# A change to a kernel

A Trainium2 kernel in raw Bass. Each change is traced through the code before it is run; then its result is given, and at the end why.

## The inputs

From the reference program:

~~~python
D_MODEL = 1024
BATCH = 1
SEQ = 256
DEPTH = 2
GMLP_GROUPS = 8
GMLP_GROUP_DIM = 64
GMLP_WIDTH = GMLP_GROUPS * GMLP_GROUP_DIM
CHUNK = 128
MLA_HEADS = 8
QK_NOPE_DIM = 64
QK_ROPE_DIM = 32
V_HEAD_DIM = 64
Q_LORA_RANK = 384
KV_LORA_RANK = 256
QK_HEAD_DIM = QK_NOPE_DIM + QK_ROPE_DIM
MLA_WIDTH = MLA_HEADS * V_HEAD_DIM
ROPE_THETA = 10000.0
Q_BLOCK = 128
IN_SPLITS = (
    GMLP_WIDTH,
    2 * GMLP_WIDTH,
    2 * GMLP_WIDTH + Q_LORA_RANK,
    2 * GMLP_WIDTH + Q_LORA_RANK + KV_LORA_RANK,
    2 * GMLP_WIDTH + Q_LORA_RANK + KV_LORA_RANK + QK_ROPE_DIM,
    2 * GMLP_WIDTH + Q_LORA_RANK + KV_LORA_RANK + QK_ROPE_DIM + D_MODEL,
)
IN_TOTAL = 2 * GMLP_WIDTH + Q_LORA_RANK + KV_LORA_RANK + QK_ROPE_DIM + 2 * D_MODEL
DENSE_FF = 2752
N_EXPERTS = 8
TOP_K = 2
EXPERT_FF = 3584
MOE_BLOCK = 128
N_DENSE = (DEPTH + 1) // 2
N_MOE = DEPTH // 2
EPS = 1e-6
kernel_name = "hybrid_gmlp_mla_moe_block"
_drawn_inputs = setup_inputs
def setup_inputs(seed: int = 0) -> dict:
    key = jax.random.key(seed)
    ks = iter(jax.random.split(key, 32))
    L, D = DEPTH, D_MODEL
    def nrm(shape, scale):
        return jax.random.normal(next(ks), shape, jnp.float32) * scale
    return {
        "x": nrm((BATCH, SEQ, D), 1.0),
        "c": nrm((BATCH, D), 1.0),
        "positions": jnp.broadcast_to(jnp.arange(SEQ, dtype=jnp.int32)[None, :], (BATCH, SEQ)),
        "ada_w": nrm((L, D, 6 * D), D ** -0.5),
        "ada_b": nrm((L, 6 * D), 0.02),
        "norm_mix_pre": 1.0 + nrm((L, D), 0.05),
        "norm_mix_post": 1.0 + nrm((L, D), 0.05),
        "norm_ffn_pre": 1.0 + nrm((L, D), 0.05),
        "norm_ffn_post": 1.0 + nrm((L, D), 0.05),
        "w_in": nrm((L, D, IN_TOTAL), D ** -0.5),
        "gmlp_ln_g": 1.0 + nrm((L, GMLP_WIDTH), 0.05),
        "gmlp_ln_b": nrm((L, GMLP_WIDTH), 0.02),
        "gmlp_ws": nrm((L, GMLP_GROUPS, CHUNK, CHUNK), CHUNK ** -0.5),
        "gmlp_bs": 1.0 + nrm((L, GMLP_GROUPS, CHUNK), 0.02),
        "mla_q_norm": 1.0 + nrm((L, Q_LORA_RANK), 0.05),
        "mla_w_uq": nrm((L, Q_LORA_RANK, MLA_HEADS * QK_HEAD_DIM), Q_LORA_RANK ** -0.5),
        "mla_kv_norm": 1.0 + nrm((L, KV_LORA_RANK), 0.05),
        "mla_w_ukv": nrm((L, KV_LORA_RANK, MLA_HEADS * (QK_NOPE_DIM + V_HEAD_DIM)), KV_LORA_RANK ** -0.5),
        "w_branch_a": nrm((L, GMLP_WIDTH, D), GMLP_WIDTH ** -0.5),
        "w_branch_b": nrm((L, MLA_WIDTH, D), MLA_WIDTH ** -0.5),
        "w_out": nrm((L, D, D), D ** -0.5),
        "ffn_w_gate": nrm((N_DENSE, D, DENSE_FF), D ** -0.5),
        "ffn_w_up": nrm((N_DENSE, D, DENSE_FF), D ** -0.5),
        "ffn_w_down": nrm((N_DENSE, DENSE_FF, D), DENSE_FF ** -0.5),
        "moe_router": nrm((N_MOE, D, N_EXPERTS), D ** -0.5),
        "moe_router_bias": nrm((N_MOE, N_EXPERTS), 0.01),
        "moe_w1": nrm((N_MOE, N_EXPERTS, D, EXPERT_FF), D ** -0.5),
        "moe_w3": nrm((N_MOE, N_EXPERTS, D, EXPERT_FF), D ** -0.5),
        "moe_w2": nrm((N_MOE, N_EXPERTS, EXPERT_FF, D), EXPERT_FF ** -0.5),
    }
def setup_inputs(seed=0):
    import zlib
    import numpy as np
    out = dict(_drawn_inputs(seed))
    spreads = {}
    factors = {'mla_q_norm': 5.888, 'gmlp_ln_b': 2.67}
    for name, (base, spread) in spreads.items():
        noise = np.random.default_rng([zlib.crc32(name.encode()), seed]).standard_normal(out[name].shape)
        drawn = base * np.exp(spread * noise) if base else spread * noise
        out[name] = __import__('jax').numpy.asarray(drawn.astype(out[name].dtype))
    for name, factor in factors.items():
        out[name] = (out[name] * factor).astype(out[name].dtype)
    return out
~~~

## The kernel

This version passes the check below. Parts that the changes do not touch are left out, as marked.

~~~python
from contextlib import ExitStack
import numpy as np
import concourse.bass as bass
from concourse import mybir
P = 128
D = 1024
SEQ = 256
T = SEQ // P
K = D // P
L = 2
GROUPS, GDIM = 8, 64
GW = GROUPS * GDIM
HEADS, NOPE, ROPE, VD = 8, 64, 32, 64
# ... lines 14 to 23 left out
EXPERTS = 8
# ... lines 25 to 28 left out
ITEMS = EXPERTS + SPARE
CH = 2048
NRAW, NSPLIT = 7, 3
PER_ITEM = 6 * NG
EPS = 1e-6
# ... lines 34 to 41 left out
AX = mybir.AxisListType.X
SH_M, SC_M, G_M, SH_F, SC_F, G_F = range(6)
# ... lines 44 to 48 left out
COL_BS = COL_KVN + L * KC
COL_WR = COL_BS + L * GROUPS
COL_POST = COL_WR + K * EXPERTS
# ... lines 52 to 73 left out
WEIGHTS = mixer_chunks(0) + ffn_chunks() + mixer_chunks(1)
CHUNK = {name: s for s, (name, _, _, _) in enumerate(WEIGHTS)}
NW = len(WEIGHTS)
# ... lines 77 to 89 left out
        for a, (_, _, at) in enumerate(ADA_AT):
# ... lines 91 to 96 left out
NR = len(STREAM)
GATES = [(l, v) for l, v in ADA if v in (G_M, G_F)]
def spot(kind, g, half=1, first=False):
# ... lines 100 to 112 left out
    return out
LAST = [(PER_ITEM - 2 + h, "w2", NG - 1, h, False) for h in range(2)]
# ... lines 115 to 121 stand in the diff
BR_BANK = (0, 1, 6, 4)
GATE_BANK = {"ga0": 6, "gb0": 3, "ga1": 3, "gb1": 6, "ga2": 3, "gb2": 6, "ga3": 3, "gb3": 6}
AB_BANK = ((5, 0), (1, 2))
def build(nc, A, out):
    with ExitStack() as ctx:
        def sb(name, shape, dt=f32):
            return ctx.enter_context(nc.sbuf_tensor(name, shape, dt))
        def sem(name):
            return ctx.enter_context(nc.semaphore(name))
# ... lines 131 to 135 left out
        r3 = sb("r3", [P, T * D])
        r4 = sb("r4", [P, 4 * 512])
        r5 = sb("r5", [P, T * HEADS * VD])
        r6 = sb("r6", [P, 2 * HEADS * SEQ])
        r7 = sb("r7", [P, D])
        gate_m = sb("gate_m", [P, D])
        cbc = sb("c_rows", [P, D])
        hTh, hTl = (sb(n, [P, K, SEQ], f32r) for n in ("hT_hi", "hT_lo"))
# ... lines 144 to 146 left out
        AB = sb("scale_shift", [P, 2 * L, 2, K])
        ident = sb("ident", [P, P])
        ones = sb("ones", [P, P])
        before = sb("before", [P, P])
        mask = sb("mask", [P, 2 * P])
        slots = sb("slots", [P, P])
# ... lines 153 to 155 left out
        ms, rstd = sb("mean_sq", [P, 4]), sb("rstd", [P, 4])
# ... lines 157 to 162 left out
        lt_mask = sb("lt_mask", [P, EXPERTS, EXPERTS])
        spare_no = sb("spare_no", [P, SPARE, EXPERTS])
        rb = sb("router_bias", [P, EXPERTS])
        eidx = sb("expert_idx", [P, EXPERTS])
        pos_tab, gate_tab = (sb(n, [P, T, ITEMS]) for n in ("pos_tab", "gate_tab"))
        pg = sb("pg", [P, T])
        vals = sb("slot_vals", [P, T, 4])
# ... lines 170 to 173 left out
        rows_x = nc.dram_tensor("rows_x", [SEQ, D], f32, kind="Internal").ap()
        rows_y = nc.dram_tensor("rows_y", [SEQ + P, D], f32, kind="Internal").ap()
        gate_rows = nc.dram_tensor("gate_rows", [len(GATES), K, P], f32, kind="Internal").ap()
        info = sb("info", [P, ITEMS + 1], i32)
        gv = sb("ada_gate", [P, len(GATES), K])
        ps = ctx.enter_context(nc.psum_tensor("ps", [P, 8, 512], f32))
        y_sb = r2[:, :].rearrange("p (t d) -> p t d", t=T)
# ... lines 181 to 186 stand in the diff
        k_tok = r4[:, 0:T * HEADS * QKD].rearrange("p (t h d) -> p t h d", t=T, h=HEADS)
        pT = r3[:, 0:4 * 512].rearrange("p (u s) -> p u s", u=4)
        lat = r4[:, 0:T * LATC * P].rearrange("p (t d) -> p t d", t=T)
        S = r4[:, :].rearrange("p (u s) -> p u s", u=4)
# ... lines 191 to 197 left out
        xn = r6[:, T * D:2 * T * D].rearrange("p (t d) -> p t d", t=T)
# ... lines 199 to 210 left out
        def col(at, n=1):
            return cols[:, at:at + n]
# ... lines 213 to 217 left out
        used = sem("used")
        ws_in, ln_in = sem("ws_in"), sem("ln_in")
        gv_ready, gate_out, gate_m_in, gate_f_in = (sem(n) for n in ("gv_ready", "gate_out", "gate_m_in", "gate_f_in"))
# ... lines 221 to 224 left out
        var_ready, rstd_ready = sem("var_ready"), sem("rstd_ready")
        sq_done, diag_ready, xt_full = (sem(n) for n in ("sq_done", "diag_ready", "xt_full"))
        hf_ready, hth_ready, ht_ready = sem("hf_ready"), sem("hth_ready"), sem("ht_ready")
# ... lines 228 to 232 left out
        sc_full, s_ready, nmx_ready, p_ready = (sem(n) for n in ("sc_full", "s_ready", "nmx_ready", "p_ready"))
        pT_full, pT_copied, o_full, o_ready = (sem(n) for n in ("pT_full", "pT_copied", "o_full", "o_ready"))
        brT_full, brTh_ready, brT_ready = sem("brT_full"), sem("brTh_ready"), sem("brT_ready")
        sig_done, mg_done, mth_ready, mt_ready = (sem(n) for n in ("sig_done", "mg_done", "mth_ready", "mt_ready"))
        y_full, x_done, sum_ready = sem("y_full"), sem("x_done"), sem("sum_ready")
        silu_done, hb_done, hbh_ready, hb_ready = (sem(n) for n in ("silu_done", "hb_done", "hbh_ready", "hb_ready"))
        router_full, ex_in, ex_done, sel_ready, count_full, pos_ready, gates_ready, route_ready = (
            sem(n) for n in ("router_full", "ex_in", "ex_done", "sel_ready", "count_full", "pos_ready", "gates_ready",
                             "route_ready"))
        m_pos, m_gath, m_xf, m_xh, m_x = (sem(n) for n in ("m_pos", "m_gath", "m_xf", "m_xh", "m_x"))
        m_gt, m_gtc, m_silu, m_hb, m_t, m_hh, m_h = (sem(n) for n in ("m_gt", "m_gtc", "m_silu", "m_hb", "m_t", "m_hh", "m_h"))
# ... lines 244 to 249 stand in the diff
        p_step = sem("p_step")
        block = ctx.enter_context(nc.Block())
        @block.sync
        def _(sp):
            sp.dma_start(cols[:, :], A["cols"]).then_inc(consts_in, 16)
            sp.dma_start(cbc[:, :], A["c"].to_broadcast([P, D])).then_inc(cbc_in, 16)
            for r, (kind, n, q) in enumerate(STREAM):
                if r >= NRAW:
                    sp.wait_ge(raw_done, r - NRAW + 1)
                if kind == "ada":
                    l, v = ADA[n]
                    src, e = A["w_ada"][l, v, q], CH
                else:
                    _, t, (a, b), e = WEIGHTS[n]
                    src = A[t][a, b]
# ... lines 265 to 267 left out
            def item_loads(i, chunks, expert):
                for c, kind, g, half, before_ in chunks:
                    sp.wait_ge(raw_done, i * PER_ITEM + (NR + c - NRAW + 1))
                    e = expert - 1 if before_ else expert
                    src = A["moe_" + kind]
                    src = src[e, g, half] if isinstance(e, int) else \
                        src[bass.ds(e, 1), g, half, :, :].rearrange("e p n -> p (e n)")
                    slot = (NR + c) % NRAW
# ... lines 276 to 340 left out
            def link(ins):
                steps[0] += 1
                ins.then_inc(p_step, 1)
                pool.wait_ge(p_step, steps[0])
# ... lines 345 to 406 left out
        def _(act):
# ... lines 408 to 419 left out
            def need(name):
                act.wait_ge(used, CHUNK[name] + 1)
            def item_hi(i, lo_c, hi_c):
                for c in range(lo_c, hi_c):
                    slot, s = (NR + c) % NRAW, (NW + c) % NSPLIT
                    act.wait_ge(raw_full[slot], i * (16 * PER_ITEM // NRAW) + 16 * ((NR + c) // NRAW + 1))
                    act.wait_ge(used, i * PER_ITEM + (NW + c - NSPLIT + 1))
                    act.activation(hi[:, s, :], raw[:, slot, :], ACT.Copy).then_inc(hi_done, 1)
            roots, xs = [0], [0]
            def root(n, at=0):
                roots[0] += 1
                act.wait_ge(var_ready, roots[0])
                act.activation(rstd[:, at:at + n], ms[:, at:at + n], ACT.Sqrt).then_inc(rstd_ready, 1)
# ... lines 433 to 435 left out
            def x_norm():
                for t in range(T):
                    xs[0] += 1
                    if xs[0] > T:
                        act.wait_ge(x_done, xs[0] - T)
                    square(x[:, t, :].rearrange("p (c s) -> p c s", c=2), t, T + t)
                    root(1, T + t)
            def y_norm(n, name):
                for t in range(T):
                    if t == 0:
                        act.wait_ge(y_full, n + 1)
                    else:
                        need(name)
                    square(ps[:, Y_BANK[n][t]:Y_BANK[n][t] + 2, :], t, t)
                    root(1, t)
# ... lines 451 to 459 left out
            def h_hi(n):
                for b in range(4):
                    act.wait_ge(hf_ready, 4 * n + b + 1)
                    act.activation(hTh[:, 2 * b:2 * b + 2, :], hf[:, 2 * b:2 * b + 2, :], ACT.Copy).then_inc(hth_ready, 1)
# ... lines 464 to 469 left out
            def mixer(l):
# ... lines 471 to 576 left out
                for h in range(2):
                    act.wait_ge(mg_done, 8 * l + 4 * h + 4)
# ... lines 579 to 588 stand in the diff
                    upto(f"fu{j}")
                    need(f"fu{j}")
                    for i in (2 * j, 2 * j + 1):
                        if i >= 4:
                            act.wait_ge(hb_ready, i - 3)
                        act.activation(r4[:, (i % 4) * SEQ:(i % 4 + 1) * SEQ], ps[:, i % 3, 0:SEQ], ACT.Silu).then_inc(silu_done, 1)
                    for i in (2 * j, 2 * j + 1):
                        act.wait_ge(hb_done, i + 1)
                        if i >= K:
                            act.wait_ge(used, CHUNK[f"fd{(i - K) // 2}"] + 1)
                        act.activation(bTh[:, i % K, :], r4[:, (i % 4) * SEQ:(i % 4 + 1) * SEQ], ACT.Copy).then_inc(hbh_ready, 1)
                act.activation(warm[:, :], warm[:, :], ACT.Sqrt)
                upto(f"fd{FG - 1}")
                y_norm(1, f"fd{FG - 1}")
                x_norm()
# ... lines 604 to 614 stand in the diff
                               r3[:, 512 * h:512 * h + 512].rearrange("p (k s) -> p k s", k=4), ACT.Copy).then_inc(m_xh, 1)
            def hidden_hi(i, g):
                act.wait_ge(m_t, i * NG + g + 1)
                act.activation(bTh[:, hslots(g), 0:P], ps[:, 6, :].rearrange("p (c s) -> p c s", c=4), ACT.Copy).then_inc(m_hh, 1)
            def weighted_y(i, par, last):
                act.wait_ge(used, i * PER_ITEM + (NW + last + 1))
                act.wait_ge(rows_out, (i + 1) * 16)
# ... lines 622 to 633 stand in the diff
                for g in range(NG):
                    c = spot("w1", g, 1, first)
# ... lines 636 to 639 left out
                    act.wait_ge(used, i * PER_ITEM + (NW + c + 1))
# ... lines 641 to 690 left out
        def _(dve):
            steps = [0]
            def link(ins):
                steps[0] += 1
                ins.then_inc(v_step, 1)
                dve.wait_ge(v_step, steps[0])
# ... lines 697 to 750 left out
            def root(n):
                link(dve.tensor_scalar(ms[:, 0:n], ms[:, 0:n], EPS, None, ALU.add))
                dve.reciprocal(ms[:, 0:n], ms[:, 0:n]).then_inc(var_ready, 1)
                roots[0] += 1
                dve.wait_ge(rstd_ready, roots[0])
            def mean_square(src, scratch, at, width):
                return dve.scalar_tensor_tensor(scratch, src, 1.0 / width, src, ALU.mult, ALU.mult, accum_out=ms[:, at:at + 1])
            def item_lo(i, lo_c, hi_c):
                for c in range(lo_c, hi_c):
                    slot, s = (NR + c) % NRAW, (NW + c) % NSPLIT
                    dve.wait_ge(hi_done, i * PER_ITEM + (NW + c + 1))
                    dve.tensor_tensor(lo[:, s, :], raw[:, slot, :], hi[:, s, :].bitcast(f32), ALU.subtract).then_inc(raw_done, 1)
            squares = [0]
            def inverse(at):
                squares[0] += 1
                dve.wait_ge(sq_done, squares[0])
                link(dve.tensor_scalar(ms[:, at:at + 1], ms[:, at:at + 1], EPS, None, ALU.add))
                dve.reciprocal(ms[:, at:at + 1], ms[:, at:at + 1]).then_inc(var_ready, 1)
                roots[0] += 1
# ... lines 770 to 781 left out
            def h_part(n):
                h_full(n, 0)
                for b in range(1, 4):
                    h_full(n, b)
                    h_rest(n, b - 1)
                h_rest(n, 3)
            def post(n, y, gate, arrived):
                dve.wait_ge(arrived, 16 * (n // 2 + 1))
                for t in range(T):
                    inverse(t)
                    link(dve.tensor_tensor(y_sb[:, t, :].rearrange("p (c s) -> p c s", c=2), y[t],
                                           gate[:, :].rearrange("p (c s) -> p c s", c=2), ALU.mult))
                    if t:
                        dve.wait_ge(rstd_ready, roots[0])
                        inverse(T)
                        residual(n, t)
                        dve.wait_ge(rstd_ready, roots[0])
                        diagonal(0)
                        inverse(T + 1)
                        dve.wait_ge(rstd_ready, roots[0])
                        diagonal(1)
                    else:
                        dve.wait_ge(rstd_ready, roots[0])
                        residual(n, t)
            def residual(n, t):
                dve.scalar_tensor_tensor(x[:, t, :], y_sb[:, t, :], rstd[:, t:t + 1], x[:, t, :], ALU.mult, ALU.add).then_inc(x_done, 1)
                dve.wait_ge(x_done, T * n + t + 1)
            def in_psum(n):
                return [ps[:, b:b + 2, :] for b in Y_BANK[n]]
# ... lines 811 to 832 left out
            def mixer(l):
# ... lines 834 to 925 left out
                def branch_lo(i):
                    t = i % T
                    dve.wait_ge(brTh_ready, 4 * l + i + 1)
                    dst = slice(4 * (i // T), 4 * (i // T) + 4), slice(t * P, (t + 1) * P)
# ... lines 930 to 947 left out
                for j in range(4):
# ... lines 949 to 951 left out
                    dve.wait_ge(used, CHUNK[f"m{l}.ab{j}"] + 1)
                    dve.wait_ge(sig_done, 8 * l + 2 * j + 2)
                    for m_ in range(2):
                        mm = 2 * j + m_
                        sg = S[:, (mm + 2) % 4, :]
                        link(dve.tensor_tensor(sg, sg, ps[:, AB_BANK[j % 2][m_], :], ALU.mult))
# ... lines 958 to 966 stand in the diff
                    upto(f"fu{j}")
# ... lines 968 to 976 left out
                post(1, in_psum(1), gate_f, gate_f_in)
# ... lines 978 to 984 stand in the diff
                n = int(np.prod(shape))
                v = r4[:, 1024 + at[0]:1024 + at[0] + n]
                at[0] += n
# ... lines 988 to 1022 stand in the diff
                link(dve.reduce_sum(small[:, T:2 * T], ex, AX))
                link(dve.reciprocal(small[:, T:2 * T], small[:, T:2 * T]))
                for t in range(T):
                    m = dve.tensor_scalar(gate_tab[:, t, 0:E], ex[:, t, :], small[:, T + t:T + t + 1], None, ALU.mult)
# ... lines 1027 to 1034 stand in the diff
                link(dve.reduce_sum(orank, ee, AX))
                link(dve.tensor_tensor(one, spare_no[:, :, :], orank.unsqueeze(1).to_broadcast([P, SPARE, E]), ALU.is_equal))
# ... lines 1037 to 1051 left out
            def one_hot(t, value):
                return dve.tensor_scalar(r4[:, t * P:(t + 1) * P], slots[:, :], pg[:, t:t + 1], value, ALU.is_equal, ALU.mult)
# ... lines 1054 to 1056 left out
            def select(i, by_row):
                dve.tensor_copy(pg[:, :], pos_tab[:, :, bass.ds(i, 1)].rearrange("p t o -> p (t o)"))
                dve.tensor_copy(vals[:, :, 2], gate_tab[:, :, bass.ds(i, 1)].rearrange("p t o -> p (t o)")).then_inc(v_loop, 1)
                dve.wait_ge(v_loop, i + 1)
                for t in range(T):
                    m = one_hot(t, 1.0 if by_row else rstd[:, T + t:T + t + 1])
# ... lines 1063 to 1076 stand in the diff
                    dve.wait_ge(rows_out, i * 16)
                dve.tensor_copy(gidx[:, :], ps[:, 7, 0:1])
                dve.tensor_copy(held[:, par, :], ps[:, 7, 0:4]).then_inc(v_rows, 1)
                dve.wait_ge(v_rows, 2 * i + 1)
                dve.scalar_tensor_tensor(srow[:, :], held[:, par, 1:2], ndump[:, :], held[:, par, 0:1], ALU.mult, ALU.add).then_inc(v_rows, 1)
                dve.wait_ge(v_rows, 2 * i + 2)
                dve.tensor_scalar(sidx[:, par:par + 1], srow[:, :], dump[:, :], None, ALU.add).then_inc(idx_ready, 1)
            def gathered(i, h, first):
                dve.wait_ge(m_gath, i * 2 + h + 1)
                bank = 6 if first and h else 7
# ... lines 1087 to 1091 left out
            def gathered_lo(i, par, h):
                dve.wait_ge(m_xh, i * 2 + h + 1)
                at = slice(par * P, (par + 1) * P)
                dve.tensor_tensor(hTl[:, 4 * h:4 * h + 4, at], r3[:, 512 * h:512 * h + 512].rearrange("p (k s) -> p k s", k=4),
                                  hTh[:, 4 * h:4 * h + 4, at].bitcast(f32), ALU.subtract).then_inc(m_x, 1)
# ... lines 1097 to 1105 left out
            def add_y(i, q, bank=7):
# ... lines 1107 to 1109 left out
                elif q == 0:
                    dve.wait_ge(m_acc, (i - (EXPERTS - 1)) * 4)
# ... lines 1112 to 1138 stand in the diff
                for g in range(NG):
                    upto_c(spot("w1", g, 1, first) + 2)
# ... lines 1141 to 1147 left out
                        gathered(i + 1, g - (NG - 2), False)
                    upto_c(spot("w3", g, 1, first) + 2)
# ... lines 1150 to 1155 stand in the diff
                        gathered_lo(i + 1, 1 - par, g - (NG - 2))
                if not ahead:
# ... lines 1158 to 1160 left out
            def drain(i):
                for q in range(4):
                    add_y(i, q, DRAIN[q])
                dve.wait_ge(m_acc, (i - (EXPERTS - 1)) * 4 + 4)
# ... lines 1165 to 1211 left out
        def _(pe):
            def three(o, wh, wl, mh, ml, first, last):
                pe.matmul(o, wh, mh, start=first, stop=False)
                pe.matmul(o, wh, ml, start=False, stop=False)
                return pe.matmul(o, wl, mh, start=False, stop=last)
# ... lines 1217 to 1220 left out
            def finish(name, m):
                m.then_inc(used, 1)
            def h_turn(n):
                for t in range(T):
                    pe.wait_ge(diag_ready, T * n + t + 1)
                    for k in range(K):
                        m = pe.matmul(ps[:, X_BANKS[n][k // 2], (k % 2) * SEQ + t * P:(k % 2) * SEQ + (t + 1) * P],
                                      x[:, t, k * P:(k + 1) * P], diag[:, t, :], start=True, stop=True)
                        if t == T - 1 and k % 2:
                            m.then_inc(xt_full, 1)
# ... lines 1231 to 1243 left out
            def mixer(l):
# ... lines 1245 to 1396 left out
                for j in (2, 3):
                    for half, name in enumerate((f"ga{j}", f"gb{j}")):
                        pe.wait_ge(sig_done, 8 * l + 2 * j - 1 + half)
                        for m_ in range(2):
                            gate(name, m_)
                    pe.wait_ge(mg_done, 8 * l + 2 * j - 2)
# ... lines 1403 to 1421 stand in the diff
                    wh, wl = chunk(f"fd{j}")
                    pe.wait_ge(hb_ready, 2 * j + 2)
                    for t in range(T):
# ... lines 1425 to 1430 left out
                        if j == FG - 1 and t == 0:
                            m.then_inc(y_full, 1)
                    finish(f"fd{j}", m)
                for j in range(FG):
                    for half, name in enumerate((f"fg{j}", f"fu{j}")):
                        wh, wl = chunk(name)
                        for m_ in range(2):
# ... lines 1438 to 1440 left out
                            for k in range(K):
                                if i == 0 and half == 0 and k % 2 == 0:
                                    pe.wait_ge(ht_ready, 4 + k // 2 + 1)
# ... lines 1444 to 1449 left out
                down(FG - 1)
# ... lines 1451 to 1475 stand in the diff
                    for t in range(T):
                        m = pe.matmul(ps[:, bank, kk * P:(kk + 1) * P], x[:, t, k * P:(k + 1) * P], r4[:, t * P:(t + 1) * P],
                                      start=(t == 0), stop=(t == T - 1))
                m.then_inc(m_gath, 1)
# ... lines 1480 to 1488 left out
            def item(i, par, first, ahead):
# ... lines 1490 to 1492 left out
                def up(kind, g):
                    for half in range(2):
                        if kind == "w1" and g == 0:
                            pe.wait_ge(m_x, i * 2 + half + 1)
                        wh, wl = part(spot(kind, g, half, first))
                        for kk in range(4):
                            k = 4 * half + kk
                            w = slice(kk * GRP, (kk + 1) * GRP)
                            at = slice(par * P, (par + 1) * P)
# ... lines 1502 to 1517 stand in the diff
                    if g:
# ... lines 1519 to 1523 left out
                    if first and ahead and g == 1:
                        pe.wait_ge(first_hot, 1)
                        slot_rows()
                    if ahead and g == 3:
                        pe.wait_ge(m_pos, i + 2)
                        pe.wait_ge(idx_ready, i + 1)
                        slot_rows()
                    if not ahead and g == 3:
                        for t in range(T):
                            m = pe.transpose(ps[:, 7, t * P:(t + 1) * P], r4[:, 256 + t * P:256 + (t + 1) * P], ident[:, :])
                        m.then_inc(m_gt, 1)
                    if ahead and g == NG - 2:
                        pe.wait_ge(rows_in, i * 16 + 16)
                        turn_rows(0)
# ... lines 1538 to 1545 stand in the diff
                    elif not first:
                        down(i - 1, NG - 1, spot("w2", NG - 1, 0))
# ... lines 1548 to 1552 left out
            def down(i, g, c0, turn_next=False, last=False):
                pe.wait_ge(m_h, i * NG + g + 1)
                for half in range(2):
                    n = c0 + half
                    pe.wait_ge(raw_done, i * PER_ITEM + (NR + n + 1))
                    wh, wl = hi[:, (NW + n) % NSPLIT, :], lo[:, (NW + n) % NSPLIT, :]
# ... lines 1559 to 1585 left out
            item(0, 0, True, True)
            for i in range(1, EXPERTS - 1):
# ... lines 1588 to 1593 stand in the diff
                    with pe.If(i < spare + EXPERTS):
                        item(i, 0, True, False)
                        drain(i)
OUT_SHAPE = (1, SEQ, D)
def rows_of(w, kc, tiles=None):
# ... lines 1599 to 1652 left out
~~~

## The check

Each version is built for the chip and then run in the instruction-level simulator with its race detector on. The run must end, and the outputs must be finite and agree with the reference within bounds. A version can fail by a data race, a semaphore race, a deadlock, NaN or inf, wrong values, a read of memory that it has not written, or a refusal by the build. The simulator fills memory that was never written with NaN and refuses most reads of bytes that still belong to an earlier tile.

## Change 1, to the kernel above

~~~diff
--- before.py
+++ after.py
@@ -115,7 +115,8 @@
 DRAIN = (7, 0, 1, 2)
 Y_BANK = [(3, 5), (3, 5), (3, 5)]
 X_BANKS = [(0, 1, 2, 3)] * 4
-R_BANK = (7, 4)
+R_BANK = (0, 5)
+RAW_BANK = (1, 3)
 QT_BANK, KT_BANK = (1, 2, 3, 4), (5, 6, 0, 1)
 S_BANK = {0: 2, 2: 3, 3: 4, 1: 5, 4: 0, 5: 1}
 PT_BANK = {0: 2, 2: 3, 3: 4, 1: 5, 4: 4, 5: 5}
@@ -181,6 +182,7 @@
         v_g = r2[:, 0:T * GW].rearrange("p (t d) -> p t d", t=T)
         u_g = r2[:, T * GW:2 * T * GW].rearrange("p (t d) -> p t d", t=T)
         scratch = r3[:, 0:T * D].rearrange("p (t d) -> p t d", t=T)
+        scratch_m = r5[:, :].rearrange("p (c s) -> p c s", c=2)
         hf = r3[:, 0:K * SEQ].rearrange("p (k s) -> p k s", k=K)
         NQ = T * (HEADS + 1) * QKD
         qk = r3[:, 0:NQ].rearrange("p (t h d) -> p t h d", t=T, h=HEADS + 1)
@@ -244,6 +246,8 @@
         m_yc, m_sc, m_acc, m_y0 = sem("m_yc"), sem("m_sc"), sem("m_acc"), sem("m_y0")
         xn_ready, xn_out, y_zero = sem("xn_ready"), sem("xn_out"), sem("y_zero")
         first_hot, idx_full, idx_ready = sem("first_hot"), sem("idx_full"), sem("idx_ready")
+        xr_full, xr_act, xr_dve = sem("xr_full"), sem("xr_act"), sem("xr_dve")
+        bw_ready, bw_full, ov_ready, hot0_ready, m_xa = (sem(n) for n in ("bw_ready", "bw_full", "ov_ready", "hot0_ready", "m_xa"))
         rows_in, rows_out, y_in = sem("rows_in"), sem("rows_out"), sem("y_in")
         o_done, out_done = sem("o_done"), sem("out_done")
         v_step, v_loop, v_rows = sem("v_step"), sem("v_loop"), sem("v_rows")
@@ -579,10 +583,9 @@
                     act.activation(hTh[:, 4 * h:4 * h + 4, :], merged[:, 4 * h:4 * h + 4, :], ACT.Copy).then_inc(mth_ready, 1)
                 act.activation(warm[:, :], warm[:, :], ACT.Sqrt)
                 upto(f"m{l}.wo3")
-                if l == L - 1:
-                    item_hi(0, 0, 2)
-                y_norm(2 * l, f"m{l}.wo3")
-                x_norm()
+                if l == 0:
+                    y_norm(0, "m0.wo3")
+                    x_norm()
             def ffn():
                 h_hi(1)
                 for j in range(FG):
@@ -604,11 +607,44 @@
             mixer(0)
             ffn()
             mixer(1)
-            h_hi(3)
+            def square_m(src, at):
+                act.activation(scratch_m, src, ACT.Square, scale=D ** -0.5, accum_out=ms[:, at:at + 1]).then_inc(sq_done, 1)
+            def raw_turned(t, half):
+                act.wait_ge(xr_full, 2 * t + half + 1)
+                act.activation(hf[:, 4 * half:4 * half + 4, t * P:(t + 1) * P],
+                               ps[:, RAW_BANK[t] + half, :].rearrange("p (k s) -> p k s", k=4), ACT.Copy).then_inc(xr_act, 1)
+            item_hi(0, 0, 1)
+            for t in range(T):
+                if t:
+                    need("m1.wo3")
+                else:
+                    act.wait_ge(y_full, 3)
+                square_m(ps[:, Y_BANK[2][t]:Y_BANK[2][t] + 2, :], t)
+                root(1, t)
+                if t:
+                    for half in range(2):
+                        raw_turned(0, half)
+                act.wait_ge(x_done, 2 * T + t + 1)
+                square_m(x[:, t, :].rearrange("p (c s) -> p c s", c=2), T + t)
+                if t:
+                    raw_turned(1, 1)
+                root(1, T + t)
+            for t in range(T):
+                m = act.activation(xn[:, t, :], x[:, t, :], ACT.Copy, scale=rstd[:, T + t:T + t + 1])
+            m.then_inc(xn_ready, 1)
+            item_hi(0, 1, 2)
             act.activation(warm[:, :], warm[:, :], ACT.Exp)
-            item_hi(0, 2, 3)
             act.wait_ge(ex_in, 1)
             act.activation(r4[:, 1024:1024 + T * EXPERTS], r4[:, 1024:1024 + T * EXPERTS], ACT.Exp).then_inc(ex_done, 1)
+            def first_hi(h):
+                act.wait_ge(m_gath, h + 1)
+                for kk in (2, 3):
+                    k = 4 * h + kk
+                    m = act.activation(r3[:, k * P:(k + 1) * P], ps[:, 7 - h, kk * P:(kk + 1) * P], ACT.Identity,
+                                       scale=AB[:, 3, 0, k:k + 1], bias=AB[:, 3, 1, k:k + 1])
+                m.then_inc(m_xa, 1)
+                act.wait_ge(m_xa, h + 1)
+                gather_hi(0, 0, h)
             def gather_hi(i, par, h):
                 act.wait_ge(m_xf, i * 2 + h + 1)
                 act.activation(hTh[:, 4 * h:4 * h + 4, par * P:(par + 1) * P],
@@ -622,12 +658,14 @@
                 act.activation(r5[:, :].rearrange("p (c s) -> p c s", c=2), ps[:, 4:6, :], ACT.Identity,
                                scale=held[:, par, 2:3]).then_inc(m_yc, 1)
             def item(i, par, first, ahead):
-                if first:
+                if first and ahead:
+                    for h in range(2):
+                        first_hi(h)
+                elif first:
                     for h in range(2):
                         gather_hi(i, par, h)
-                    if not ahead:
-                        item_hi(i, 0, 2)
-                at = [(3 if ahead else 2) if first else 0]
+                    item_hi(i, 0, 2)
+                at = [2 if first else 0]
                 def upto_c(c):
                     item_hi(i, at[0], c + 1)
                     at[0] = max(at[0], c + 1)
@@ -958,9 +996,8 @@
                         dve.tensor_tensor(merged[:, mm, :], sg[:, 0:SEQ], sg[:, SEQ:2 * SEQ], ALU.add).then_inc(mg_done, 1)
                 merged_lo(1)
                 upto(f"m{l}.wo3")
-                if l == L - 1:
-                    item_lo(0, 0, 2)
-                post(2 * l, in_psum(2 * l), gate_m, gate_m_in)
+                if l == 0:
+                    post(0, in_psum(0), gate_m, gate_m_in)
             def ffn():
                 h_part(1)
                 for j in range(FG):
@@ -978,7 +1015,6 @@
             mixer(0)
             ffn()
             mixer(1)
-            h_part(3)
             E = EXPERTS
             at = [0]
             def tile(*shape):
@@ -988,35 +1024,66 @@
                 return v.rearrange("p (a b) -> p a b", a=shape[0]) if len(shape) == 2 else (
                     v.rearrange("p (a b c) -> p a b c", a=shape[0], b=shape[1]) if len(shape) == 3 else v)
             ex, sel, lg, rank = tile(T, E), tile(T, E), tile(T, E), tile(T, E)
+            wra, bw, base = tile(K, E), tile(E), tile(E)
+            wrb = tile(K, E)
             cmp, eq = tile(T, E, E), tile(T, E, E)
             ov, orank, ee, one, which, w3 = tile(E), tile(E), tile(E, E), tile(SPARE, E), tile(SPARE, E), tile(T, SPARE, E)
             info_f = tile(ITEMS + 1)
-            for t in range(T):
+            wr = col(COL_WR, K * E).rearrange("p (k e) -> p k e", k=K)
+            link(dve.tensor_tensor(wrb, wr, AB[:, 3, 1, :].unsqueeze(2).to_broadcast([P, K, E]), ALU.mult))
+            dve.tensor_tensor(wra, wr, AB[:, 3, 0, :].unsqueeze(2).to_broadcast([P, K, E]), ALU.mult)
+            dve.reduce_sum(bw, wrb.rearrange("p k e -> p e k"), AX).then_inc(bw_ready, 1)
+            item_lo(0, 0, 1)
+            def top_two(t):
                 dve.wait_ge(router_full, t + 1)
-                m = dve.tensor_tensor(lg[:, t, :], ps[:, R_BANK[t], 0:E], rb[:, :], ALU.add)
-            link(m)
-            for t in range(T):
+                dve.wait_ge(rstd_ready, roots[0] if t else roots[0] - 2)
+                link(dve.scalar_tensor_tensor(lg[:, t, :], ps[:, R_BANK[t], 0:E], rstd[:, T + t:T + t + 1], base, ALU.mult, ALU.add))
                 other = lg[:, t, :].unsqueeze(1).to_broadcast([P, E, E])
                 own = lg[:, t, :].unsqueeze(2).to_broadcast([P, E, E])
                 dve.tensor_tensor(cmp[:, t], other, own, ALU.is_gt)
-                m = dve.tensor_tensor(eq[:, t], other, own, ALU.is_equal)
-            link(m)
-            for t in range(T):
-                m = dve.tensor_tensor(eq[:, t], eq[:, t], lt_mask[:, :, :], ALU.mult)
-            link(m)
-            link(dve.tensor_tensor(cmp, cmp, eq, ALU.add))
-            link(dve.reduce_sum(rank, cmp, AX))
-            dve.tensor_scalar(sel, rank, 1.5, None, ALU.is_lt).then_inc(sel_ready, 1)
-            dve.wait_ge(sel_ready, 1)
+                link(dve.tensor_tensor(eq[:, t], other, own, ALU.is_equal))
+                link(dve.tensor_tensor(eq[:, t], eq[:, t], lt_mask[:, :, :], ALU.mult))
+                link(dve.tensor_tensor(cmp[:, t], cmp[:, t], eq[:, t], ALU.add))
+                link(dve.reduce_sum(rank[:, t, :], cmp[:, t], AX))
+                dve.tensor_scalar(sel[:, t, :], rank[:, t, :], 1.5, None, ALU.is_lt).then_inc(sel_ready, 1)
+                dve.wait_ge(sel_ready, t + 1)
+            def first_slots(t):
+                dve.wait_ge(count_full, t + 1)
+                slot = pos_tab[:, t, 0:E]
+                link(dve.scalar_tensor_tensor(slot, ps[:, 0, 32 + t * E:32 + (t + 1) * E], 1.0, sel[:, t, :], ALU.add, ALU.mult))
+                dve.tensor_scalar(slot, slot, -1.0, None, ALU.add).then_inc(pos_ready, 1)
+                dve.wait_ge(pos_ready, t + 1)
+                dve.tensor_scalar(r4[:, t * P:(t + 1) * P], slots[:, :], pos_tab[:, t, 0:1], rstd[:, T + t:T + t + 1],
+                                  ALU.is_equal, ALU.mult).then_inc(m_pos if t else hot0_ready, 1)
+            def mixed(t):
+                dve.wait_ge(used, CHUNK["m1.wo3"] + 1) if t else dve.wait_ge(y_full, 3)
+                link(dve.tensor_tensor(y_sb[:, t, :].rearrange("p (c s) -> p c s", c=2), ps[:, Y_BANK[2][t]:Y_BANK[2][t] + 2, :],
+                                       gate_m[:, :].rearrange("p (c s) -> p c s", c=2), ALU.mult))
+                inverse(t)
+            dve.wait_ge(gate_m_in, 16 * L)
+            mixed(0)
+            dve.wait_ge(rstd_ready, roots[0])
+            residual(2, 0)
+            inverse(T)
+            mixed(1)
+            dve.wait_ge(bw_full, 1)
+            dve.tensor_tensor(base, ps[:, R_BANK[0], 16:16 + E], rb[:, :], ALU.add)
+            dve.wait_ge(rstd_ready, roots[0])
+            residual(2, 1)
+            dve.wait_ge(xr_full, 3)
+            dve.tensor_copy(hf[:, 0:4, P:2 * P], ps[:, RAW_BANK[1], :].rearrange("p (k s) -> p k s", k=4)).then_inc(xr_dve, 1)
+            inverse(T + 1)
+            top_two(0)
+            first_slots(0)
+            top_two(1)
+            first_slots(1)
             link(dve.reduce_max(small[:, 0:T], lg, AX))
             for t in range(T):
                 m = dve.tensor_scalar(ex[:, t, :], lg[:, t, :], small[:, t:t + 1], None, ALU.subtract)
             m.then_inc(ex_in, 1)
-            dve.wait_ge(count_full, 1)
-            slot = pos_tab[:, :, 0:E]
-            link(dve.scalar_tensor_tensor(slot, ps[:, 7, 32:32 + T * E].rearrange("p (t e) -> p t e", t=T), 1.0, sel, ALU.add, ALU.mult))
-            dve.tensor_scalar(slot, slot, -1.0, None, ALU.add).then_inc(pos_ready, 1)
-            dve.wait_ge(pos_ready, 1)
+            dve.wait_ge(count_full, T + 1)
+            dve.tensor_scalar(ov, ps[:, 0, 48:48 + E], P + 0.5, None, ALU.is_gt).then_inc(ov_ready, 1)
+            dve.wait_ge(ov_ready, 1)
             def gates():
                 dve.wait_ge(ex_done, 1)
                 link(dve.tensor_tensor(ex, ex, sel, ALU.mult))
@@ -1027,8 +1094,6 @@
                 m.then_inc(gates_ready, 1)
                 dve.wait_ge(gates_ready, 1)
             def spares():
-                dve.wait_ge(count_full, 2)
-                link(dve.tensor_scalar(ov, ps[:, R_BANK[1], 32:32 + E], P + 0.5, None, ALU.is_gt))
                 dve.memset(info_f[:, 0:ITEMS], 0.0)
                 link(dve.reduce_sum(info_f[:, ITEMS:ITEMS + 1], ov, AX))
                 link(dve.tensor_tensor(ee, lt_mask[:, :, :], ov.unsqueeze(1).to_broadcast([P, E, E]), ALU.mult))
@@ -1063,14 +1128,6 @@
                     if not by_row or i == EXPERTS - 1:
                         m = gate_hot(t)
                 m.then_inc(m_pos, 1)
-            def select_first():
-                link(dve.tensor_copy(pg[:, :], pos_tab[:, :, 0]))
-                for t in range(T):
-                    m = one_hot(t, rstd[:, T + t:T + t + 1])
-                m.then_inc(m_pos, 1)
-                gates()
-                dve.tensor_copy(vals[:, :, 2], gate_tab[:, :, 0]).then_inc(v_loop, 1)
-                dve.wait_ge(v_loop, 1)
             def rows(i, par, later=True):
                 dve.wait_ge(idx_full, i + 1)
                 if later:
@@ -1112,27 +1169,32 @@
                 dve.wait_ge(m_sc, (i - (EXPERTS - 1)) * 4 + q + 1)
                 dve.tensor_tensor(ya, ya, ps[:, bank, :], ALU.add).then_inc(m_acc, 1)
             def item(i, par, first, ahead):
-                if first:
-                    if ahead:
-                        select_first()
-                        item_lo(0, 2, 3)
-                    else:
-                        dve.wait_ge(m_gt, i - (EXPERTS - 1))
-                        select(i, False)
+                if first and ahead:
+                    for h in range(2):
+                        dve.wait_ge(m_gath, h + 1)
+                        for kk in (0, 1):
+                            k = 4 * h + kk
+                            m = dve.tensor_scalar(r3[:, k * P:(k + 1) * P], ps[:, 7 - h, kk * P:(kk + 1) * P],
+                                                  AB[:, 3, 0, k:k + 1], AB[:, 3, 1, k:k + 1], ALU.mult, ALU.add)
+                        m.then_inc(m_xf, 1)
+                    gathered_lo(0, 0, 0)
+                    item_lo(0, 1, 2)
+                    gathered_lo(0, 0, 1)
+                    link(dve.tensor_copy(pg[:, :], pos_tab[:, :, 0]))
+                    for t in range(T):
+                        m = one_hot(t, 1.0)
+                    m.then_inc(first_hot, 1)
+                    gates()
+                    dve.tensor_copy(vals[:, :, 2], gate_tab[:, :, 0]).then_inc(v_loop, 1)
+                    dve.wait_ge(v_loop, 1)
+                elif first:
+                    dve.wait_ge(m_gt, i - (EXPERTS - 1))
+                    select(i, False)
                     for h in range(2):
                         gathered(i, h, True)
                         gathered_lo(i, par, h)
-                    if ahead:
-                        for t in range(T):
-                            m = one_hot(t, 1.0)
-                        m.then_inc(first_hot, 1)
-                        for t in range(T):
-                            m = dve.tensor_scalar(xn[:, t, :], x[:, t, :], rstd[:, T + t:T + t + 1], None, ALU.mult)
-                        m.then_inc(xn_ready, 1)
-                        spares()
-                    else:
-                        item_lo(i, 0, 2)
-                at = [(3 if ahead else 2) if first else 0]
+                    item_lo(i, 0, 2)
+                at = [2 if first else 0]
                 def upto_c(c):
                     item_lo(i, at[0], c + 1)
                     at[0] = max(at[0], c + 1)
@@ -1150,6 +1212,8 @@
                     hidden(i, g, first)
                     if first and ahead and g == 1:
                         rows(i, par, False)
+                    if first and ahead and g == 4:
+                        spares()
                     if ahead and g == 3:
                         rows(i + 1, 1 - par)
                     if ahead and g >= NG - 2:
@@ -1403,19 +1467,27 @@
                     branch(j)
                 pe.wait_ge(sig_done, 8 * l + 8)
                 pe.wait_ge(mg_done, 8 * l + 6)
-                for j in range(4):
+                def project(j, t):
                     wh, wl = chunk(f"m{l}.wo{j}")
                     pe.wait_ge(mt_ready, 2 * l + 1 + j // 2)
+                    for half in range(2):
+                        for kk in range(2):
+                            k = 2 * j + kk
+                            w = slice(kk * D + half * 512, kk * D + (half + 1) * 512)
+                            m = three(ps[:, Y_BANK[2 * l][t] + half, :], hTh[:, k, t * P:(t + 1) * P], hTl[:, k, t * P:(t + 1) * P],
+                                      wh[:, w], wl[:, w], k == 0, k == K - 1)
+                    return m
+                for j in range(4 if l == 0 else 2):
                     for t in range(T):
-                        for half in range(2):
-                            for kk in range(2):
-                                k = 2 * j + kk
-                                w = slice(kk * D + half * 512, kk * D + (half + 1) * 512)
-                                m = three(ps[:, Y_BANK[2 * l][t] + half, :], hTh[:, k, t * P:(t + 1) * P], hTl[:, k, t * P:(t + 1) * P],
-                                          wh[:, w], wl[:, w], k == 0, k == K - 1)
+                        m = project(j, t)
                         if j == 3 and t == 0:
                             m.then_inc(y_full, 1)
                     finish(f"m{l}.wo{j}", m)
+                if l == L - 1:
+                    project(2, 0)
+                    project(3, 0).then_inc(y_full, 1)
+                    finish(f"m{l}.wo2", project(2, 1))
+                    finish(f"m{l}.wo3", project(3, 1))
             def ffn():
                 h_turn(1)
                 def down(j):
@@ -1451,25 +1523,53 @@
             mixer(0)
             ffn()
             mixer(1)
-            h_turn(3)
-            for k in range(K):
-                if k % 2 == 0:
-                    pe.wait_ge(hf_ready, 12 + k // 2 + 1)
-                for t in range(T):
-                    m = pe.matmul(ps[:, R_BANK[t], 0:EXPERTS], hf[:, k, t * P:(t + 1) * P],
-                                  col(COL_WR + k * EXPERTS, EXPERTS), start=(k == 0), stop=(k == K - 1))
-                    if k == K - 1:
-                        m.then_inc(router_full, 1)
+            sel = r4[:, 1024 + T * EXPERTS:1024 + 2 * T * EXPERTS].rearrange("p (t e) -> p t e", t=T)
+            wra = r4[:, 1024 + 4 * T * EXPERTS:1024 + 4 * T * EXPERTS + K * EXPERTS].rearrange("p (k e) -> p k e", k=K)
+            bw = r4[:, 1024 + 4 * T * EXPERTS + K * EXPERTS:1024 + 4 * T * EXPERTS + (K + 1) * EXPERTS]
+            def turn_raw(t):
+                pe.wait_ge(x_done, 2 * T + t + 1)
+                for k in range(K):
+                    m = pe.transpose(ps[:, RAW_BANK[t] + k // 4, (k % 4) * P:(k % 4 + 1) * P], x[:, t, k * P:(k + 1) * P], ident[:, :])
+                    if k % 4 == 3:
+                        m.then_inc(xr_full, 1)
+            def route(t, half):
+                for k in range(4 * half, 4 * half + 4):
+                    m = pe.matmul(ps[:, R_BANK[t], 0:EXPERTS], hf[:, k, t * P:(t + 1) * P], wra[:, k, :],
+                                  start=(k == 0), stop=(k == K - 1))
+                if half:
+                    m.then_inc(router_full, 1)
+            def count(dst, tiles):
+                for n, (lhs, t) in enumerate(tiles):
+                    m = pe.matmul(ps[:, 0, dst:dst + EXPERTS], lhs[:, :], sel[:, t, :], start=(n == 0), stop=(n == len(tiles) - 1))
+                m.then_inc(count_full, 1)
+            def gather_first(t):
+                for k in range(K):
+                    m = pe.matmul(ps[:, 7 - k // 4, (k % 4) * P:(k % 4 + 1) * P], x[:, t, k * P:(k + 1) * P], r4[:, t * P:(t + 1) * P],
+                                  start=(t == 0), stop=(t == T - 1))
+                    if t and k % 4 == 3:
+                        m.then_inc(m_gath, 1)
+            turn_raw(0)
+            pe.wait_ge(bw_ready, 1)
+            pe.matmul(ps[:, R_BANK[0], 16:16 + EXPERTS], ones[:, :], bw, start=True, stop=True).then_inc(bw_full, 1)
+            pe.wait_ge(xr_act, 1)
+            route(0, 0)
+            turn_raw(1)
+            pe.wait_ge(xr_act, 2)
+            route(0, 1)
+            pe.wait_ge(xr_dve, 1)
+            route(1, 0)
+            pe.wait_ge(xr_act, 3)
+            route(1, 1)
             pe.wait_ge(sel_ready, 1)
-            sel = r4[:, 1024 + T * EXPERTS:1024 + 2 * T * EXPERTS].rearrange("p (t e) -> p t e", t=T)
-            for t in range(T):
-                for s in range(t + 1):
-                    m = pe.matmul(ps[:, 7, 32 + t * EXPERTS:32 + (t + 1) * EXPERTS], before[:, :] if s == t else ones[:, :], sel[:, s, :],
-                                  start=(s == 0), stop=(s == t))
-            m.then_inc(count_full, 1)
-            for s in range(T):
-                m = pe.matmul(ps[:, R_BANK[1], 32:32 + EXPERTS], ones[:, :], sel[:, s, :], start=(s == 0), stop=(s == T - 1))
-            m.then_inc(count_full, 1)
+            count(32, [(before, 0)])
+            pe.wait_ge(hot0_ready, 1)
+            gather_first(0)
+            pe.wait_ge(sel_ready, 2)
+            count(40, [(ones, 0), (before, 1)])
+            count(48, [(ones, 0), (ones, 1)])
+            pe.wait_ge(m_pos, 1)
+            gather_first(1)
+            pe.wait_ge(ov_ready, 1)
             def gather(i, part, bank=7):
                 for kk in range(4):
                     k = 4 * part + kk
@@ -1502,16 +1602,12 @@
                             m = three(ps[:, (0 if kind == "w1" else 2) + g % 2, :], hTh[:, k, at], hTl[:, k, at],
                                       wh[:, w], wl[:, w], k == 0, k == K - 1)
                         m.then_inc(used, 1)
-                if first:
+                if first and not ahead:
                     pe.wait_ge(m_pos, i + 1)
-                    if not ahead:
-                        pe.wait_ge(m_acc, (i - (EXPERTS - 1)) * 4)
-                    if ahead:
-                        pe.wait_ge(pos_ready, 1)
-                        pe.wait_ge(ht_ready, 16)
+                    pe.wait_ge(m_acc, (i - (EXPERTS - 1)) * 4)
                     gather(i, 0)
                     gather(i, 1, 6)
-                else:
+                elif not first:
                     pe.wait_ge(m_silu, i * NG)
                 for g in range(NG):
                     up("w1", g)
@@ -1538,8 +1634,6 @@
                     if ahead and g == NG - 1:
                         pe.wait_ge(m_xf, i * 2 + 3)
                         turn_rows(1)
-                    if first and ahead and g == 0:
-                        pe.wait_ge(route_ready, 1)
                     up("w3", g)
                     if g:
                         down(i, g - 1, spot("w2", g - 1, 0), turn_next=not ahead and g == NG - 1)
@@ -1588,6 +1682,7 @@
                 item(i, i % 2, False, True)
             item(EXPERTS - 1, 1, False, False)
             drain(EXPERTS - 1)
+            pe.wait_ge(route_ready, 1)
             spare = pe.value_load(info[0:1, ITEMS:ITEMS + 1], min_val=0, max_val=SPARE)
             with pe.If(spare > 0):
                 with pe.Fori(EXPERTS, ITEMS) as i:
~~~

### Trace

1. The hunks, in order.
- `R_BANK` becomes (0, 5); `RAW_BANK` (1, 3) is new.
- `scratch_m` is a view of `r5`.
- New semaphores: `xr_full`, `xr_act`, `xr_dve`, `bw_ready`, `bw_full`, `ov_ready`, `hot0_ready`, `m_xa`.
- ACT: layer 1's `y_norm`/`x_norm`/`h_hi(3)` become inline squares, roots and `raw_turned`. `xn` moves to ACT, and `first_hi` is new.
- DVE: `h_part(3)` and `post(2)` go. `wra`, `bw`, `base`, `top_two`, `first_slots` and `mixed` come. `select_first` is inlined in `item`, and `spares()` moves to g == 4.
- PE: `project`, `turn_raw`, `route`, `count` and `gather_first` come. `route_ready` is now waited just before `value_load`.

2. Root and square counts. ACT order is y0, x0, y1, x1 (`square_m(..., t)`, `root(1, t)`, `square_m(..., T + t)`, `root(1, T + t)`). DVE calls `inverse(0)` in `mixed(0)`, `inverse(T)`, `inverse(1)` in `mixed(1)`, `inverse(T + 1)`. The four pair one to one. `top_two(0)` waits for `roots[0] - 2`, the second of the four, which is `rstd[T]`. The counts agree.

3. Is there a cycle? PE `turn_raw(0)` waits `x_done` 5, from `residual(2, 0)`, which needs only y0's root. `bw_full` then comes from PE. `route(0, 0)` needs `xr_act` 1, which ACT gives after y1's root. `turn_raw(1)` needs `x_done` 6, which DVE gives after `bw_full`. ACT's `raw_turned(1, 1)` needs `xr_full` 4, which follows from `turn_raw(1)`. No printed wait points backwards.

4. Scratch layout in `r4`. `ex, sel, lg, rank` take 4·16 = 64 floats, `wra` takes 64, and `bw` starts at 128. PE's offsets are 4·T·E = 64 for `wra` and 64 + 64 = 128 for `bw`, so they match. `bw_ready` comes after `wra` and `wrb` on the DVE queue.

5. Reuse of `r3`. `hf` covers 0:2048, and the gathered rows cover 0:1024. DVE and ACT write those rows only after `m_gath` 1 and 2. PE raises these in `gather_first(1)`, behind every `route` matmul; the Trainium skill states that matmuls complete in program order. In `first_hi`, ACT writes part of `r3` and then `act.wait_ge(m_xa, h + 1)` before `gather_hi` reads it. `m_xf` covers DVE's part. This closes.

6. Y and raw banks. `turn_raw(1)` writes banks 3 and 4, where y0 lay. Its wait for `x_done` 6 follows DVE's `mixed(0)` and, through `sq_done`, ACT's square. `route(1, 0)` writes bank 5, where y1 lay; `xr_dve` follows `mixed(1)` and the square. Both are ordered by waits.

7. `xn` on ACT. The new lines are `root(1, T + t)` at the end of the t = 1 trip, then for t in 0, 1 `act.activation(xn[:, t, :], x[:, t, :], ACT.Copy, scale=rstd[:, T + t:T + t + 1])`. Who writes `rstd`? ACT itself: `act.activation(rstd[:, at:at + n], ...).then_inc(rstd_ready, 1)`. Does ACT wait for that completion?
- t = 0 reads `rstd[2]`. Between its write and this read ACT waits `x_done` 6. `residual(2, 1)` raised that after DVE waited for the third root, which includes `rstd[2]`. Ordered.
- t = 1 reads `rstd[3]`, from the last root. The instructions after that root are the xn copy for t = 0 and then this read. ACT executes no wait between them. DVE waits on that root in `top_two(1)`, but nothing returns to ACT before the read.

The read of `rstd[:, 3:4]` therefore has no semaphore behind its write. The Trainium skill says that a same-engine read-after-write is not made safe by queue order on DVE, and gives a ScalarE accumulator output used as the next op's `scale` as a case read stale. One instruction stands between here, which may hide it in time but is no semaphore. The file guards such pairs elsewhere with `link` and the `m_xa` wait. In the old code DVE formed `xn`, after waiting on `rstd_ready`. This is an unordered pair on every schedule.

8. Bank 0 between PE and DVE. PE writes `bw` into columns 16:24, raises `bw_full`, waits `xr_act` 1 and runs `route(0, 0)` into columns 0:8 of the same bank. DVE reads `ps[:, R_BANK[0], 16:16 + E]` after `mixed(1)` and `bw_full`. `xr_act` 1 follows y1's root, hence `inverse(1)`, but the base read comes after `inverse(1)`. So PE's write and DVE's read of bank 0 have no order between them. The bytes differ; the Trainium skill says that disjoint columns of one bank and quadrant still collide.

9. The second bank 0 case. `count(40, ...)` raises `count_full` to 2, and PE goes straight on to `count(48, ...)` in bank 0. `first_slots(1)` waits `count_full` 2 and reads columns 40:48. Nothing holds `count(48)` back. For t = 0 the `hot0_ready` wait closes the same question.

10. ACT against DVE on one bank. The old `post` called `inverse(t)`, with its `sq_done` wait, before reading y. `mixed(0)` now reads banks 3 and 4 on `y_full` 3, and ACT's square reads them on the same `y_full` 3. In the first gather, `first_hi` (kk 2, 3) and DVE (kk 0, 1) both read bank 7 − h on `m_gath` h + 1. The skill counts read against read as a collision.

11. The remaining moves. `ov_ready` guards bank 0 before item 0's first `w1` group. `first_slots` fills `pos_tab` before `one_hot`. `gates()` keeps its `ex_done` wait. PE's `route_ready` wait still precedes `value_load`. The unprinted body of `spares` is not judged.

12. Weighing. Counts, waits and layout hold, so neither a hang nor wrong arithmetic is expected. Against that stand an unsynchronised ACT read of `rstd[3]` and several same-bank PSUM accesses that nothing orders: y0 under ACT and DVE, `base` against `route(0, 0)`, and `count(48)` against `first_slots(1)`. The y0 pair is met first, and all belong to one class. The forecast is a data race.

Verdict before the run: it fails with a data race (chance of passing: 17 in 100).

### Result

The version failed with a data race.

~~~text
PsumBankConflict: PSUM bank conflict (core 0): Activation READ(ps) and the earlier DVE READ(ps) both use PSUM bank 3, partitions 0-31, and nothing orders them: the earlier instruction is DVE instruction #523 and engine Activation is only synchronized with DVE instructions through #518.
Prior Instruction I-4826 : DVE TensorTensor wait:S[y_full]>=3 out=[dt.float32@r2_set:[[2048, 128], [1, 1024]]] in=[dt.float32@ps_set+1536:[[4096, 128], [1, 1024]], dt.float32@gate_m_set:[[1024, 128], [1, 1024]]] op=AluOpType.mult  update:S[v_step]++1
Current Instruction I-2166 : ACT Activation wait:S[y_full]>=3 out=[dt.float32@r5_set:[[1024, 128], [1, 1024]], dt.float32@mean_sq_set:[[4, 128], [1, 1]]] in=[dt.float32@ps_set+1536:[[4096, 128], [1, 1024]], 0, 0.03125, 0] func=ActivationFunctionType.Square  update:S[sq_done]++1
~~~

## Trying a fix

Step 10 found it: DVE #523 in `mixed(0)` and ACT's `square_m` both read bank 3 on `y_full` 3; ACT knows DVE only through #518. A repair must order them. Steps 7, 8, 9 and 10's gather need the same; `gather_first` also clears its own bank's written-bits.

~~~diff
--- before.py
+++ after.py
@@ -630,4 +630,5 @@
                     raw_turned(1, 1)
                 root(1, T + t)
+            act.wait_ge(rstd_ready, roots[0])
             for t in range(T):
                 m = act.activation(xn[:, t, :], x[:, t, :], ACT.Copy, scale=rstd[:, T + t:T + t + 1])
@@ -638,5 +639,5 @@
             act.activation(r4[:, 1024:1024 + T * EXPERTS], r4[:, 1024:1024 + T * EXPERTS], ACT.Exp).then_inc(ex_done, 1)
             def first_hi(h):
-                act.wait_ge(m_gath, h + 1)
+                act.wait_ge(m_xf, h + 1)
                 for kk in (2, 3):
                     k = 4 * h + kk
@@ -1049,5 +1050,5 @@
                 dve.wait_ge(sel_ready, t + 1)
             def first_slots(t):
-                dve.wait_ge(count_full, t + 1)
+                dve.wait_ge(count_full, 2 * t + 1)
                 slot = pos_tab[:, t, 0:E]
                 link(dve.scalar_tensor_tensor(slot, ps[:, 0, 32 + t * E:32 + (t + 1) * E], 1.0, sel[:, t, :], ALU.add, ALU.mult))
@@ -1058,7 +1059,7 @@
             def mixed(t):
                 dve.wait_ge(used, CHUNK["m1.wo3"] + 1) if t else dve.wait_ge(y_full, 3)
+                inverse(t)
                 link(dve.tensor_tensor(y_sb[:, t, :].rearrange("p (c s) -> p c s", c=2), ps[:, Y_BANK[2][t]:Y_BANK[2][t] + 2, :],
                                        gate_m[:, :].rearrange("p (c s) -> p c s", c=2), ALU.mult))
-                inverse(t)
             dve.wait_ge(gate_m_in, 16 * L)
             mixed(0)
@@ -1066,7 +1067,7 @@
             residual(2, 0)
             inverse(T)
-            mixed(1)
             dve.wait_ge(bw_full, 1)
             dve.tensor_tensor(base, ps[:, R_BANK[0], 16:16 + E], rb[:, :], ALU.add)
+            mixed(1)
             dve.wait_ge(rstd_ready, roots[0])
             residual(2, 1)
@@ -1546,5 +1547,5 @@
                 for k in range(K):
                     m = pe.matmul(ps[:, 7 - k // 4, (k % 4) * P:(k % 4 + 1) * P], x[:, t, k * P:(k + 1) * P], r4[:, t * P:(t + 1) * P],
-                                  start=(t == 0), stop=(t == T - 1))
+                                  start=(t == 0 and k % 4 == 0), stop=(t == T - 1))
                     if t and k % 4 == 3:
                         m.then_inc(m_gath, 1)
~~~

`inverse(t)` puts DVE's y read behind `sq_done`; `base` is read before `inverse(1)` lets `route(0, 0)` start; `first_slots(1)` waits for all three counts; ACT waits on `m_xf` and on its last root. One `start` per bank keeps both tiles' sums. No added wait points backwards. The remaining risk is the later `spares()`, whose hidden users of `route_ready` and of `r4` are unjudged, and the simulator's handling of the open groups. Chance of passing: 74 in 100.

The patched version stopped with an error in the simulator.

~~~text
RuntimeError: I-10275: start=False matmul into ps outside an open accumulation group in that PSUM bank (none started, already stopped, or the data belongs to another group): missing start=True?
~~~

### A second try, on top of the first

The run shows that the bank conflict is gone and that the first patch fell short at `gather_first`: the simulator refuses a `start=False` matmul outside an open group. With `start=(t == 0 and k % 4 == 0)` the blocks k = 1 to 3 of bank 7 have no start of their own, and the matmul for k = 0, t = 1 carries `stop=True` before k = 1, t = 1 runs, so that matmul ("already stopped") is likely I-10275. The change's own `start=(t == 0)` is no cure. `gather_first(0)` runs k = 0 to 3 in bank 7; by the Trainium skill's PSUM page each start clears the whole bank's written-bits, so only the last columns keep theirs, and `gather_first(1)` overwrites the other three blocks. Both forms leave several groups open in one bank. Each group has to start and stop before the next starts, so t becomes the inner loop, after `m_pos`, as `gather` does.

~~~diff
--- before.py
+++ after.py
@@ -1544,9 +1544,10 @@
                     m = pe.matmul(ps[:, 0, dst:dst + EXPERTS], lhs[:, :], sel[:, t, :], start=(n == 0), stop=(n == len(tiles) - 1))
                 m.then_inc(count_full, 1)
-            def gather_first(t):
+            def gather_first():
                 for k in range(K):
-                    m = pe.matmul(ps[:, 7 - k // 4, (k % 4) * P:(k % 4 + 1) * P], x[:, t, k * P:(k + 1) * P], r4[:, t * P:(t + 1) * P],
-                                  start=(t == 0 and k % 4 == 0), stop=(t == T - 1))
-                    if t and k % 4 == 3:
+                    for t in range(T):
+                        m = pe.matmul(ps[:, 7 - k // 4, (k % 4) * P:(k % 4 + 1) * P], x[:, t, k * P:(k + 1) * P], r4[:, t * P:(t + 1) * P],
+                                      start=(t == 0), stop=(t == T - 1))
+                    if k % 4 == 3:
                         m.then_inc(m_gath, 1)
             turn_raw(0)
@@ -1565,10 +1566,9 @@
             count(32, [(before, 0)])
             pe.wait_ge(hot0_ready, 1)
-            gather_first(0)
             pe.wait_ge(sel_ready, 2)
             count(40, [(ones, 0), (before, 1)])
             count(48, [(ones, 0), (ones, 1)])
             pe.wait_ge(m_pos, 1)
-            gather_first(1)
+            gather_first()
             pe.wait_ge(ov_ready, 1)
             def gather(i, part, bank=7):
~~~

Every column block is now one closed group of two matmuls, so the open-group rule and the written-bits both hold. `m_gath` still rises once per bank. `m_pos` follows both one-hot tiles, and the `hot0_ready` wait still keeps `count(40, ...)` off bank 0 during DVE's read. Only the early half of the gather is given up. What remains is code not yet reached: the first item, the moved `spares()` and the left-out users of its results. Chance of passing: 77 in 100.

The patched version passed the check.

The pass confirms both tries together; no hunk was tested alone, and no chip ran it. The patch cures the fault. The second try gives up the early half of the gather, and the first gives up overlap too: DVE's y read now follows ACT's square, ACT's gather reads follow `m_xf`, and `first_slots(1)` waits for the third count. "Each group has to start and stop before the next starts" is too strict for the chip: with one `start`, on the first matmul issued in the bank, groups on disjoint columns may stay open and still sum rightly. It was the simulator that refused the first try's form, which had `stop=(t == T - 1)` on every block. Both forecasts guessed at left-out lines, the users of what `spares()` makes.

## Why change 1 failed

The deciding rule, from the message and the Trainium skill's PSUM page, is that two engines on one bank and quadrant need an order, reads against reads included. Before the change, `post` called `inverse(t)`, with its `dve.wait_ge(sq_done, squares[0])`, ahead of DVE's y read, so the read followed ACT's square.

The second fault falls under another rule. As this kernel calls `matmul`, the simulator takes a `start=False` matmul only inside an open accumulation group of its bank, and by the same page a start clears the written-bits of the whole bank, not of its own columns. Where every block carries its own `start`, a block that is to be summed over two tiles therefore has to finish before the next block of that bank starts. One `start` for the whole bank would sum rightly on the chip, since the blocks use disjoint columns, but with a `stop` on every block the simulator refused it. The old `gather` had t as its inner loop.

A chip would be harmed if the reads overlap: that page measured ScalarE-read with VectorE-read raising PSUM_COLLISION, with colliding readers mostly getting wrong data.

The trace in hindsight. The forecast was right. Step 10 decided it, and step 12 correctly put the y0 pair first. Step 12 is false in "neither a hang nor wrong arithmetic is expected": `gather_first(0)` uses `start=(t == 0)` for four column groups of one bank. By the skill's `first_mm` rule each start clears the bank's bits, so at t = 1 three of the four groups overwrite their tile-0 part. That form was never run as far as the gather; the first try, with one start per bank, was refused by the simulator, and the patched version closes each group before the next. The first result shows only the bank 3 pair. The doubts of steps 7, 8 and 9 and step 10's gather banks were mended before any run reported them, so no result confirms them singly. Step 11's move of `spares()` to g == 4 held in the run that passed.

To carry over. When a rewrite moves a PSUM read ahead of the wait that followed another engine's read of the same bank, check that some wait still orders the two reads. When an accumulation loop is turned so that several groups of one bank stay open, recheck which matmuls carry `start`, and whether each group can be closed before the next one starts.
